# A change to a kernel

A Trainium2 kernel in raw Bass. Each change is traced through the code before it is run; then its result is given, and at the end why.

## The inputs

From the reference program:

~~~python
D_MODEL = 2048
BATCH = 1
SEQ = 256
DEPTH = 1
D_RNN = 2048
N_RNN_BLOCKS = 8
RNN_BLOCK = D_RNN // N_RNN_BLOCKS
CONV_WIDTH = 4
LRU_C = 8.0
N_Q_HEADS = 32
N_KV_HEADS = 4
HEAD_DIM = 64
Q_GROUP = N_Q_HEADS // N_KV_HEADS
WINDOW = 128
ATTN_BLOCK = 128
ROPE_THETA = 10000.0
D_FF = 4 * D_MODEL
RMS_EPS = 1e-6
NEG_INF = -1e30
IN_SPLITS = (D_RNN, D_RNN, N_Q_HEADS * HEAD_DIM, N_KV_HEADS * HEAD_DIM, N_KV_HEADS * HEAD_DIM, D_MODEL, D_MODEL)
IN_OFFSETS = tuple(int(o) for o in np.cumsum(IN_SPLITS)[:-1])
D_IN = int(sum(IN_SPLITS))
ATT_HEADS = 8
ATT_QK_DIM = 64
ATT_V_DIM = 2 * ATT_QK_DIM
D_ATT = ATT_HEADS * ATT_V_DIM
D_ATT_QK = ATT_HEADS * 2 * ATT_QK_DIM
Q_BLOCK = 128
D_SSM = D_MODEL // 2
SSM_GROUP = 16
SSM_GROUPS = D_SSM // SSM_GROUP
SSM_STATE = 64
DT_MIN = 1e-3
DT_MAX = 1e-1
IN_SIZES = (D_ATT_QK, D_ATT_QK, D_ATT, D_ATT, D_SSM, D_SSM, D_MODEL, D_MODEL)
N_IN = sum(IN_SIZES)
_drawn_inputs = setup_inputs
def setup_inputs(seed=0):
    out = dict(first_inputs(seed))
    for name, value in second_inputs(seed + 1).items():
        if name != "x":
            out[name + "_2"] = value
    return out
def setup_inputs(seed=0):
    import zlib
    import numpy as np
    out = dict(_drawn_inputs(seed))
    spreads = {}
    factors = {'b_rg_a': 8.0,
     'b_rg_x': 8.0,
     'attn_sinks': 3.726,
     'ln_gain_2': 8.0,
     'q_norm_gain_2': 8.0,
     'k_norm_gain_2': 8.0,
     'lambda_q1_2': 8.0,
     'lambda_k1_2': 8.0,
     'lambda_q2_2': 64.0,
     'lambda_k2_2': 64.0,
     'subln_gain_2': 64.0,
     'ssm_lambda_re_2': 64.0,
     'ssm_lambda_im_2': 64.0,
     'ssm_log_dt_2': 64.0,
     'ssm_b_re_2': 64.0,
     'ssm_b_im_2': 64.0,
     'ssm_c_re_2': 64.0,
     'ssm_c_im_2': 64.0,
     'ssm_d_2': 7.525,
     'w_glu_2': 3.001,
     'b_glu_2': 64.0}
    for name, (base, spread) in spreads.items():
        noise = np.random.default_rng([zlib.crc32(name.encode()), seed]).standard_normal(out[name].shape)
        drawn = base * np.exp(spread * noise) if base else spread * noise
        out[name] = __import__('jax').numpy.asarray(drawn.astype(out[name].dtype))
    for name, factor in factors.items():
        out[name] = (out[name] * factor).astype(out[name].dtype)
    return out
~~~

## The kernel

This version passes the check below. Parts that the changes do not touch are left out, as marked.

~~~python
from contextlib import ExitStack, contextmanager
import numpy as np
import concourse.bass as bass
from concourse import mybir
P = 128
F32 = mybir.dt.float32
F32R = mybir.dt.float32r
I32 = mybir.dt.int32
ALU = mybir.AluOpType
ACT = mybir.ActivationFunctionType
AX = mybir.AxisListType
ds = bass.ds
SEQ, D, DFF = 256, 2048, 8192
TT = SEQ // P
KT = D // P
NC = 512
QPC = NC // P
RING = 4
LEAD = RING - 1
NH = D // NC
# ... lines 21 to 32 left out
        self.eng, self.sem, self.base, self.n, self.at, self.per = eng, sem, 0, 0, None, 0
    def mark(self, ins):
        ins.then_inc(self.sem, 1)
        self.n += 1
        return ins
# ... lines 38 to 47 left out
        self.at, self.per, self.n = i, per, 0
# ... lines 49 to 51 left out
        self.at, self.n = None, 0
FIRST_ROWS = [("norm_mix_pre", 16), ("conv_w", 64), ("conv_b", 16), ("b_rg_a", 16), ("b_rg_x", 16)]
SECOND_ROWS = [("lru_lambda", 16), ("norm_mlp_pre", 16), ("ln_gain_2", 16), ("ssm_d_2", 8), ("b_glu_2", 8),
               ("ssm_lambda_re_2", 32), ("ssm_lambda_im_2", 32)]
def columns(rows):
    at, out = 0, {}
# ... lines 58 to 62 left out
COL1, COL2 = columns(FIRST_ROWS), columns(SECOND_ROWS)
def griffin_block_then_ssm_block(nc, a, inv_freq, out):
    with ExitStack() as ctx:
        def sb(name, shape, dt=F32):
# ... lines 67 to 73 left out
        def sem(name):
            return ctx.enter_context(nc.semaphore(name))
# ... lines 76 to 78 left out
        h_hi = sb("h_hi", [P, KT, SEQ], F32R)
        h_lo = sb("h_lo", [P, KT, SEQ], F32R)
        slab_dg, slab_dgr = two_views("slab_dg", [P, 2 * KT, SEQ])
        slab_d, slab_g = slab_dg[:, 0:KT, :], slab_dg[:, KT:2 * KT, :]
# ... lines 83 to 87 left out
        stg = sb("stg", [P, TT, NC])
        tmp = sb("tmp", [P, TT, NC])
        tmp2 = sb("tmp2", [P, TT, NC])
        pt1 = sb("pt1", [P, P])
        pt2 = sb("pt2", [P, P])
        ident = sb("ident", [P, P])
        cosb = sb("cosb", [P, TT, 32])
        sinb = sb("sinb", [P, TT, 32])
# ... lines 96 to 99 left out
        v_tok = sb("v_tok", [P, TT, SEQ])
        sinks = sb("sinks", [P, 32])
        mask = sb("mask", [P, 3 * P])
        ssq = sb("ssq", [P, TT, NH])
# ... lines 104 to 121 left out
        acc = [ps(f"acc{n}", [P, 2 * NC]) for n in range(2)]
        tps = ps("tps", [P, 2 * NC])
        sides = ps("sides", [P, 2 * NC])
        side = [sides[:, n * NC:(n + 1) * NC] for n in range(2)]
        raw_landed = [sem(f"raw_landed{s}") for s in range(RING)]
        acc_free = [sem(f"acc_free{n}") for n in range(2)]
# ... lines 128 to 136 stand in the diff
        e_lam_ready, lam_ready = sem("e_lam_ready"), sem("lam_ready")
        a_chain, v_chain, g_chain = sem("a_chain"), sem("v_chain"), sem("g_chain")
        sq_ready, ms_ready, rstd_ready = sem("sq_ready"), sem("ms_ready"), sem("rstd_ready")
        x_new, row_ready, row_copied = sem("x_new"), sem("row_ready"), sem("row_copied")
# ... lines 141 to 144 left out
        rgw_landed = [sem(f"rgw_landed{n}") for n in range(2)]
# ... lines 146 to 152 stand in the diff
        f_ready, half_ready, table_ready = sem("f_ready"), sem("half_ready"), sem("table_ready")
# ... lines 154 to 168 left out
        w_in, w_up, w_down = a["w_in"][0], a["w_mlp_up"][0], a["w_mlp_down"][0]
# ... lines 170 to 172 left out
        o_k = 3 * D
# ... lines 174 to 178 left out
        S = KT // 2
        K8 = 8
        PAIR = S + K8 // 2
        U_KV, U_QX = 0, 1
        U_YR = U_QX + 2 * NH
# ... lines 184 to 186 left out
        U_END = U_MLP + 8 * NH
        U_U = U_END
        U_ZS = U_U + 2
        U_Q = U_ZS + 2
        U_GLU = U_Q + 8
# ... lines 192 to 194 left out
        G_U, G_ZS, G_Q, G_GLU = U_U * S, U_ZS * S, U_Q * S, U_GLU * S
# ... lines 196 to 198 left out
        T_K, T_QX = NH, NH + 1
        T_MIX = T_QX + NH
        T_MLP_IN = T_MIX + NH
        T_MLP = T_MLP_IN + NH
        T_N2 = T_MLP + 4 * NH
        T_A = T_N2 + NH
        T_B = T_A + 2 * NH
        H_X, H_MIX, H_MLP_IN, H_MLP = 0, NH, 2 * NH, 3 * NH
# ... lines 207 to 233 left out
        def span(i, stride, const, n=1):
            return slice(const, const + n) if i is None else ds(i * stride + const, n)
        x_tok = slab_i[:, :, :].rearrange("p (t k) c -> p t (k c)", t=TT)
        e_tok = slab_e[:, :, :].rearrange("p (t k) c -> p t (k c)", t=TT)
# ... lines 238 to 251 left out
        rstd, half_rstd = small[:, 6:8], small[:, 10:12]
        row = t_low
        block = ctx.enter_context(nc.Block())
        @block.sync
# ... lines 256 to 274 stand in the diff
                src = weights[k0 * P:(k0 + 2) * P, col]
                sp.dma_start(raw[:, s % RING, :, :], src.rearrange("(t p) n -> p t n", p=P)).then_inc(raw_landed[s % RING], 16)
            def unit(weights, col, g0, k_tiles=KT, k0=0):
                for s in range(k_tiles // 2):
# ... lines 279 to 285 stand in the diff
            with sp.Fori(1, 3) as i:
# ... lines 287 to 325 left out
        def _(pool):
# ... lines 327 to 365 left out
            for n in range(5):
                pool.wait_ge(ms_ready, n + 1)
                pool.tensor_tensor(small[:, 6:8], small[:, 4:6], neg_half[:, 0:2], ALU.pow).then_inc(rstd_ready, 1)
                if n == 0:
# ... lines 370 to 375 left out
                    def normalise(i, c, p):
                        pool.wait_ge(total_ready, lin(i, 4, 4 * c + p + 1))
                        for t, at in ((0, slice(0, P)), (1, slice(P, 3 * P))):
                            r_ = att[:, 2 * p:2 * p + 2, 10 + t:11 + t].broadcast_to([P, 2, at.stop - at.start])
                            ins = pool.tensor_tensor(prob[p][:, :, at], prob[p][:, :, at], r_, ALU.mult)
                            if t == 0:
# ... lines 382 to 388 stand in the diff
                            for p in range(4):
# ... lines 390 to 437 left out
        def tok(bank):
            return bank[:, :].rearrange("p (t n) -> p t n", t=TT)
        def feat(bank):
            return bank[:, :].rearrange("p (k c) -> p k c", c=SEQ)
        def x_bank(c, b):
            if c % 2 == 0:
                return tps[:, b * SEQ:(b + 1) * SEQ]
            return side[b // 2][:, b % 2 * SEQ:(b % 2 + 1) * SEQ]
# ... lines 446 to 465 left out
        def _(act):
            chain = Chain(act, a_chain)
            def settle():
                act.wait_ge(ident_ready, 1)
            def split_hi(i, stride, const, j):
                act.wait_ge(raw_landed[j % RING], lin(i, stride // RING * 16, 16 * ((const + j) // RING + 1)))
                if i is not None or const + j >= RING:
                    act.wait_ge(pe_used, lin(i, stride, const + j - LEAD))
                nc.scalar.activation(w_hi[:, j % RING], raw[:, j % RING], ACT.Copy).then_inc(hi_ready, 1)
            def steps(i, stride, const, hooks=None, subgroups=S, start=0):
                for j in range(start, subgroups):
                    split_hi(i, stride, const, j + LEAD)
                    for f in (hooks or {}).get(j, []):
                        f()
            def unit_over(i, stride, const):
                act.wait_ge(pe_used, lin(i, stride, const + S))
            def evac_hi(dest, t_index, scale=1.0):
                act.wait_ge(tps_ready, t_index)
                settle()
                if isinstance(scale, float):
                    nc.scalar.activation(dest, feat(tps), ACT.Copy, scale=scale).then_inc(tps_hi, 1)
                    return
                for b in range(QPC):
# ... lines 489 to 516 stand in the diff
                nc.scalar.activation(pi2[:, 1, :], pi2[:, 0, :], ACT.Sin, scale=0.5).then_inc(sin_ready, 1)
            def exponentials():
                act.wait_ge(lam_exp, 1)
# ... lines 520 to 532 stand in the diff
                    settle()
                    nc.scalar.activation(k_c[:, :].unsqueeze(1), k_t[:, span(i, 1, c), :], ACT.Copy)
                    nc.scalar.activation(v_c, v_tok[:, :, span(i, 64, 64 * c, 64)], ACT.Copy)
                    nc.scalar.activation(q_c, feat(tps), ACT.Copy).then_inc(tps_free, 1)
                def exps(p):
                    act.wait_ge(neg_ready, lin(i, 4, 4 * c + p + 1))
                    settle()
                    for n in range(2):
# ... lines 541 to 545 left out
                        ins = nc.scalar.activation(prob[p][:, n, P:], prob[p][:, n, P:], ACT.Exp, bias=att[:, h, 3:4],
                                                   accum_out=att[:, h, 5:6])
                    ins.then_inc(exp_ready, 1)
                def pt_copy(p):
                    act.wait_ge(pt_done, lin(i, 4, 4 * c + p + 1))
                    nc.scalar.activation(prob_t[p % 2], turned_p, ACT.Copy).then_inc(pt_copied, 1)
                def y_hi(p):
                    act.wait_ge(pv_done, lin(i, 4, 4 * c + p + 1))
                    settle()
                    nc.scalar.activation(slab_fr[:, span(i, QPC, QPC * c + p), :].rearrange("p o (t c) -> p (o t) c", t=TT),
                                         y_banks, ACT.Copy).then_inc(att_hi, 1)
                places = [(2, q_copy)]
# ... lines 558 to 575 stand in the diff
                if k == 3:
                    act.wait_ge(acc_free[0], c + 2)
# ... lines 578 to 590 left out
            def y_high(c):
                act.wait_ge(y_ready, 2 * c + 2)
                if c == 2:
                    act.wait_ge(conv_ready, NH)
                nc.scalar.activation(slab_er[:, c * QPC:(c + 1) * QPC, :], a4, ACT.Copy).then_inc(y_hi_ready, 1)
            def gates(c):
                act.wait_ge(rg_done, c + 1)
                if c:
                    act.wait_ge(y_ready, 2 * c)
                for m in range(QPC):
                    nc.scalar.activation(r4[:, m, :], tps[:, m * SEQ:(m + 1) * SEQ], ACT.Tanh, scale=0.5,
                                         bias=half_b[:, c * QPC + m:c * QPC + m + 1])
                for m in range(QPC):
                    ins = nc.scalar.activation(i4[:, m, :], side[m // 2][:, m % 2 * SEQ:(m % 2 + 1) * SEQ], ACT.Tanh,
                                               scale=0.5, bias=half_b[:, KT + c * QPC + m:KT + c * QPC + m + 1])
                chain.mark(ins)
            def decays(c):
                chain.wait()
                act.wait_ge(lam_ready, 1)
                for m in range(QPC):
                    s2 = lru[:, 6, c * QPC + m:c * QPC + m + 1]
                    ins = nc.scalar.activation(rec4[:, m, :], r4[:, m, :], ACT.Exp, scale=s2, bias=s2)
                chain.link(ins)
                for m in range(QPC):
                    s2 = lru[:, 7, c * QPC + m:c * QPC + m + 1]
                    ins = nc.scalar.activation(r4[:, m, :], r4[:, m, :], ACT.Tanh, scale=s2, bias=s2)
                ins.then_inc(w_ready, 1)
# ... lines 618 to 630 stand in the diff
                return hooks
# ... lines 632 to 640 stand in the diff
                if n % 2 == 0:
                    unit_over(i, 4 * S, u * S)
                    if n == 2:
# ... lines 644 to 650 stand in the diff
            with act.Fori(0, NH - 1) as i:
# ... lines 652 to 661 left out
            for c in range(NH):
                u = U_OUT + c
                steps(None, 0, u * S, ({3: [lambda: mix_high(None, NH - 1)]}, {5: [s5_trig_]}, None, None)[c])
                unit_over(None, 0, u * S)
                for t in range(TT):
# ... lines 667 to 685 stand in the diff
            act.wait_ge(rstd_ready, 3)
            act.wait_ge(t_ready, 1)
            act.wait_ge(coef_ready, 1)
            with act.Fori(0, NH) as f:
                with chain.loop(f, NH, 32):
# ... lines 691 to 703 left out
                    for n in range(8):
# ... lines 705 to 710 left out
                        if n < 4:
                            unit_over(f, 8 * S, (U_MLP + n) * S)
                            act.wait_ge(stg_ready, f * 4 + (T_MLP + n))
                            for t in range(TT):
                                ins = nc.scalar.activation(tmp[:, t, :], tok(acc[(U_MLP + n) % 2])[:, t, :], ACT.Relu,
                                                           scale=rstd[:, t:t + 1])
# ... lines 717 to 719 left out
            for t in range(TT):
                ins = nc.scalar.activation(slab_d[:, 8 * t:8 * t + 8, :].rearrange("p k c -> p (k c)"), e_tok[:, t, :], ACT.Square,
                                           accum_out=ssq[:, t, 0:1])
            ins.then_inc(sq_ready, 1)
            ln_gain = pt2[:, COL2["ln_gain_2"]:COL2["ln_gain_2"] + KT]
            for c in range(NH):
                if c >= 2:
                    steps(None, 0, G_U, None, c - 1, start=c - 2)
# ... lines 728 to 735 stand in the diff
                for n in range(2):
# ... lines 737 to 852 left out
        def _(dve):
            chain = Chain(dve, v_chain)
            V = nc.vector
            def split_lo(i, stride, const, j):
                dve.wait_ge(hi_ready, lin(i, stride, const + j + 1))
                V.tensor_tensor(w_lo[:, j % RING], raw[:, j % RING], w_hi[:, j % RING].bitcast(F32), ALU.subtract)\
                    .then_inc(lo_ready, 1)
            def steps(i, stride, const, hooks=None, subgroups=S, start=0):
                for j in range(start, subgroups):
                    split_lo(i, stride, const, j + LEAD)
                    for f in (hooks or {}).get(j, []):
                        f()
            def unit_over(i, stride, const):
                dve.wait_ge(pe_used, lin(i, stride, const + S))
            def evac_lo(hi, lo, hi_index, scale=1.0):
                dve.wait_ge(tps_hi, hi_index)
                if isinstance(scale, float):
                    V.scalar_tensor_tensor(lo, feat(tps), scale, hi.bitcast(F32), ALU.mult, ALU.subtract)\
                        .then_inc(tps_free, 1)
                    return
                for b in range(QPC):
                    ins = V.scalar_tensor_tensor(lo[:, b, :], tps[:, b * SEQ:(b + 1) * SEQ], scale[:, b:b + 1],
                                                 hi[:, b, :].bitcast(F32), ALU.mult, ALU.subtract)
                ins.then_inc(tps_free, 1)
            def mean_square(columns, sq_index):
                dve.wait_ge(sq_ready, sq_index)
                if columns > 1:
                    chain.link(V.tensor_reduce(small[:, 8:10], ssq[:, :, 0:columns], AX.X, ALU.add))
                    src = small[:, 8:10]
                else:
                    src = ssq[:, :, 0]
                V.tensor_scalar(small[:, 4:6], src, 1.0 / D, EPS, ALU.mult, ALU.add).then_inc(ms_ready, 1)
            def reduce_angle(x, k, r):
                chain.link(V.tensor_scalar(k, x, 1.0 / TWO_PI, ROUND, ALU.mult, ALU.add))
                chain.link(V.tensor_scalar(k, k, ROUND, None, ALU.subtract))
                chain.link(V.scalar_tensor_tensor(r, k, -PI_A, x, ALU.mult, ALU.add))
# ... lines 889 to 906 stand in the diff
                dve.wait_ge(side_landed, 64)
                chain.mark(V.tensor_copy(small[:, 2:4], small[:, 0:2].bitcast(I32)))
# ... lines 909 to 916 left out
            def cosines_and_lambda():
                dve.wait_ge(sin_ready, 1)
                chain.link(V.tensor_tensor(pi2[:, 4, :], pi2[:, 1, :], pi2[:, 1, :], ALU.mult))
# ... lines 920 to 925 stand in the diff
                log_dt = s5p[:, 10:12, :].rearrange("p a t -> p (a t)").rearrange("p (t h) -> p t h", h=2)
# ... lines 927 to 931 left out
                for g in range(2):
                    chain.mark(V.tensor_reduce(parity[:, g:g + 1], groups[:, :, g, :], AX.XY, ALU.add))
                chain.wait()
# ... lines 935 to 944 stand in the diff
                chain.link(V.reciprocal(s_at, s_at))
# ... lines 946 to 956 left out
            def rotate(bank, heads, t, dest, twice):
# ... lines 958 to 964 left out
                for d in dest:
                    chain.mark(V.tensor_tensor(d[:, :, 0, :], xc[:, :, 0, :], xs[:, :, 1, :], ALU.subtract))
                    ins = V.tensor_tensor(d[:, :, 1, :], xc[:, :, 1, :], xs[:, :, 0, :], ALU.add)
# ... lines 968 to 975 stand in the diff
                ins = rotate(tok(acc[0]), 4, t, [both[:, :, e] for e in range(2)], t == TT - 1)
            ins.then_inc(stg_ready, 1)
            dve.wait_ge(stg_ready, T_K + 1)
            dve.sem_inc(acc_free[0], 1)
# ... lines 980 to 989 left out
            def attention(i, c):
# ... lines 991 to 1000 left out
                def totals(p):
                    of = att[:, 2 * p:2 * p + 2, :]
                    dve.wait_ge(exp_ready, lin(i, 4, 4 * c + p + 1))
                    chain.link(V.tensor_tensor(of[:, :, 8:10], of[:, :, 4:6], of[:, :, 6:8], ALU.add))
                    V.reciprocal(of[:, :, 10:12], of[:, :, 8:10]).then_inc(total_ready, 1)
                def y_lo(p):
# ... lines 1007 to 1009 left out
                    V.tensor_tensor(lo, y_banks, hi.bitcast(F32), ALU.subtract).then_inc(att_out, 1)
                places = []
# ... lines 1012 to 1023 stand in the diff
            reset = keep[:, 1:2, :].broadcast_to([P, QPC, SEQ])
# ... lines 1025 to 1040 left out
            def states(c):
# ... lines 1042 to 1045 left out
                chain.link(V.scalar_tensor_tensor(r4, r4, 0.5, i4, ALU.mult, ALU.mult))
                for m in range(QPC):
# ... lines 1048 to 1054 stand in the diff
                at = slice(c * QPC, (c + 1) * QPC)
                dve.wait_ge(y_hi_ready, c + 1)
                chain.mark(V.tensor_tensor(slab_ir[:, at, :], a4, slab_er[:, at, :].bitcast(F32), ALU.subtract))
            beside_xr, beside_yr = attention(None, NH - 1)
# ... lines 1059 to 1064 stand in the diff
                    for k, at in ((2, 1), (1, 2), (0, 6)):
                        hooks.setdefault(at, []).append(lambda k=k: conv_add(c + 1, k))
                return hooks
# ... lines 1068 to 1073 stand in the diff
                if n % 2:
                    unit_over(i, 4 * S, u * S)
                    dve.wait_ge(acc_free[(u - 1) % 2], lin(i, 2, (u - 1) // 2 + 1))
                    V.scalar_tensor_tensor((tmp2 if n == 1 else tmp)[:, :, :], tmp[:, :, :], 1.0, tok(acc[u % 2]),
                                           ALU.add, ALU.mult).then_inc(acc_free[u % 2], 1)
# ... lines 1079 to 1141 left out
            for c in range(NH):
# ... lines 1143 to 1147 left out
                V.tensor_tensor(e_tok[:, :, at], tok(acc[u % 2]), post[:, 0:1, at].broadcast_to([P, TT, NC]), ALU.mult)\
                    .then_inc(acc_free[u % 2], 1)
            def residual(c, scaled):
                at = slice(c * NC, (c + 1) * NC)
                for t in range(TT):
# ... lines 1153 to 1165 stand in the diff
            dve.wait_ge(rstd_ready, 2)
# ... lines 1167 to 1219 left out
            steps(None, 0, G_U, start=2)
# ... lines 1221 to 1227 stand in the diff
                V.tensor_tensor(u_feat[:, c * QPC:(c + 1) * QPC, :], feat(acc[(U_U + c) % 2]), rows, ALU.mult)\
                    .then_inc(acc_free[(U_U + c) % 2], 1)
# ... lines 1230 to 1396 left out
        def _(pe):
# ... lines 1398 to 1430 left out
            def turn(i, stride, t_index, blocks=QPC):
                pe.wait_ge(stg_ready, lin(i, stride, t_index + 1))
                if i is not None or t_index:
                    pe.wait_ge(tps_free, lin(i, stride, t_index))
                for t in range(TT):
                    for b in range(blocks):
# ... lines 1437 to 1463 stand in the diff
                        pe.wait_ge(tps_free, lin(i, 1, c + T_QX + 1))
# ... lines 1465 to 1489 left out
                for p, at in enumerate(SOFT_AT):
# ... lines 1491 to 1497 stand in the diff
                beside_xr, beside_q = attention(i, 0)
                unit(i, 2 * S, (U_QX + 1) * S, 2, U_QX + 1, h_hi, h_lo, by_feature=True, hooks=beside_xr)
                unit(i, 2 * S, (U_QX + 2) * S, 2, U_QX + 2, h_hi, h_lo, hooks=beside_q)
            beside_xr, beside_yr = attention(None, NH - 1)
# ... lines 1502 to 1532 left out
            for c in range(NH):
                unit(None, 0, (U_OUT + c) * S, 0, U_OUT + c, slab_dr, slab_gr,
                     hooks={5: [lambda: turn(None, 0, T_MIX + NH - 1)]} if c == 0 else None,
                     before={6: [lambda: pe.wait_ge(tps_free, T_MIX + NH)]} if c == 0 else None)
            for c in range(NH):
                turn_x(c, T_MLP_IN, 0)
            pe.wait_ge(tps_free, T_MLP_IN + NH)
            with pe.Fori(0, NH) as f:
                for n in range(8):
                    hooks = {5: [lambda c=n - 1: turn(f, 4, T_MLP + c)]} if 1 <= n <= 4 else None
                    before = {6: [lambda: pe.wait_ge(tps_free, f * 4 + (T_MLP + 4))]} if n == 4 else None
                    hi, lo = (h_hi, h_lo) if n < 4 else (slab_dr, slab_gr)
# ... lines 1545 to 1562 stand in the diff
                    ins = T.transpose(tps[:, n * P:(n + 1) * P], v_tok[:, 0, n * P:(n + 1) * P], ident[:, :])
                ins.then_inc(b_turned, 1)
            def turn_c(c):
                pe.wait_ge(c_ready, c + 1)
                for n in range(2):
                    ins = T.transpose(tps[:, (2 + n) * P:(3 + n) * P], v_tok[:, 1, n * P:(n + 1) * P], ident[:, :])
# ... lines 1569 to 1575 stand in the diff
                    pe.wait_ge(rot_ready, n)
# ... lines 1577 to 1671 left out
~~~

## The check

Each version is built for the chip and then run in the instruction-level simulator with its race detector on. The run must end, and the outputs must be finite and agree with the reference within bounds. A version can fail by a data race, a semaphore race, a deadlock, NaN or inf, wrong values, a read of memory that it has not written, or a refusal by the build. The simulator fills memory that was never written with NaN and refuses most reads of bytes that still belong to an earlier tile.

## Change 1, to the kernel above

~~~diff
--- before.py
+++ after.py
@@ -128,9 +128,11 @@
         hi_ready, lo_ready, pe_used = sem("hi_ready"), sem("lo_ready"), sem("pe_used")
         stg_ready, tps_ready, tps_hi = sem("stg_ready"), sem("tps_ready"), sem("tps_hi")
         tps_free = sem("tps_free")
-        x_landed, rows_landed, side_landed = sem("x_landed"), sem("rows_landed"), sem("side_landed")
+        side_landed = sem("side_landed")
         post_landed, lam_landed, b_landed = sem("post_landed"), sem("lam_landed"), sem("b_landed")
         out_landed = sem("out_landed")
+        x_landed = [sem(f"x_landed{c}") for c in range(NH)]
+        rows_landed = [sem(f"rows_landed{n}") for n in range(2)]
         ident_ready, pt_ready, cols_ready = sem("ident_ready"), sem("pt_ready"), sem("cols_ready")
         mask_ready, mask2_ready, v_ready = sem("mask_ready"), sem("mask2_ready"), sem("v_ready")
         ang_ready, sin_ready, lam_exp = sem("ang_ready"), sem("sin_ready"), sem("lam_exp")
@@ -146,7 +148,7 @@
         conv_ready, rg_done, w_ready = sem("conv_ready"), sem("rg_done"), sem("w_ready")
         xc_read, tap_ready, tap_added = sem("xc_read"), sem("tap_ready"), sem("tap_added")
         d_ready, root_ready, y_ready = sem("d_ready"), sem("root_ready"), sem("y_ready")
-        y_hi_ready = sem("y_hi_ready")
+        y_hi_ready, gelu_ready = sem("y_hi_ready"), sem("gelu_ready")
         z_ready, tanh_ready, zs_ready = sem("z_ready"), sem("tanh_ready"), sem("zs_ready")
         s5_ang, s5_trig, coef_ready = sem("s5_ang"), sem("s5_trig"), sem("coef_ready")
         t_ready, b_bar_ready, k_ready = sem("t_ready"), sem("b_bar_ready"), sem("k_ready")
@@ -256,19 +258,6 @@
         def _(sp):
             x_in = a["x"][0].rearrange("(t p) d -> p t d", p=P)
             x_view = slab_i[:, :, :].rearrange("p (t k) c -> p t (k c)", t=TT)
-            sp.dma_start(x_view, x_in).then_inc(x_landed, 16)
-            for rows, tile in ((FIRST_ROWS, 0), (SECOND_ROWS, 1)):
-                at = 0
-                for name, n in rows:
-                    src = a[name]
-                    if name == "conv_w":
-                        src = src[0].rearrange("w (r c) -> (w r) c", c=P)
-                    elif len(src.shape) == 3:
-                        src = src[0].rearrange("(r g) s -> r (g s)", g=2)
-                    else:
-                        src = src[0].rearrange("(r c) -> r c", c=P)
-                    sp.dma_start(stg[at:at + n, tile, 0:P], src).then_inc(rows_landed, 16)
-                    at += n
             def load(weights, col, k0, g, s):
                 if not isinstance(g, int) or g >= RING:
                     sp.wait_ge(lo_ready, g - LEAD)
@@ -279,7 +268,13 @@
                     load(weights, col, k0 + 2 * s, g0 + s, s)
             def past(i, stride, const):
                 return i * stride + (const - stride)
-            unit(w_in, slice(o_k, o_k + NC), U_KV * S)
+            for c in range(NH):
+                at = slice(c * NC, (c + 1) * NC)
+                sp.dma_start(x_view[:, :, at], x_in[:, :, at]).then_inc(x_landed[c], 16)
+                if c < LEAD:
+                    load(w_in, slice(o_k, o_k + NC), 2 * c, U_KV * S + c, c)
+            for s in range(LEAD, S):
+                load(w_in, slice(o_k, o_k + NC), 2 * s, U_KV * S + s, s)
             with sp.Fori(1, NH + 1) as i:
                 unit(w_in, ds(past(i, NC, o_q), NC), past(i, 2 * S, U_QX * S))
                 unit(w_in, ds(past(i, NC, o_xr), NC), past(i, 2 * S, (U_QX + 1) * S))
@@ -382,7 +377,7 @@
                                 chain.mark(ins)
                         ins.then_inc(norm_ready, 1)
                     load_rg(0)
-                    pool.wait_ge(stg_ready, NH)
+                    pool.wait_ge(tps_ready, NH)
                     load_rg(1)
                     with pool.Fori(0, NH - 1) as i:
                         with chain.loop(i, NH - 1, 4):
@@ -489,28 +484,37 @@
                     ins = nc.scalar.activation(dest[:, b, :], tps[:, b * SEQ:(b + 1) * SEQ], ACT.Copy,
                                                scale=scale[:, b:b + 1])
                 ins.then_inc(tps_hi, 1)
-            act.wait_ge(x_landed, 16)
-            for t in range(TT):
-                ins = nc.scalar.activation(slab_d[:, 8 * t:8 * t + 8, :].rearrange("p k c -> p (k c)"), x_tok[:, t, :], ACT.Square,
-                                           accum_out=ssq[:, t, 0:1])
-            ins.then_inc(sq_ready, 1)
-            act.wait_ge(pt_ready, 1)
-            nc.scalar.activation(pt1[:, :], tps[:, 0:P], ACT.Copy)
-            nc.scalar.activation(pt2[:, :], tps[:, P:2 * P], ACT.Copy).then_inc(cols_ready, 1)
-            def h_chunk(c, t0, col):
-                if c:
-                    act.wait_ge(tps_ready, t0 + c)
+            for rows, tile in ((FIRST_ROWS, 0), (SECOND_ROWS, 1)):
+                at = 0
+                for name, n in rows:
+                    src = a[name]
+                    if name == "conv_w":
+                        src = src[0].rearrange("w (r c) -> (w r) c", c=P)
+                    elif len(src.shape) == 3:
+                        src = src[0].rearrange("(r g) s -> r (g s)", g=2)
+                    else:
+                        src = src[0].rearrange("(r c) -> r c", c=P)
+                    act.dma_start(stg[at:at + n, tile, 0:P], src).then_inc(rows_landed[tile], 16)
+                    at += n
+            def pt_copy_(n):
+                act.wait_ge(pt_ready, n + 1)
+                nc.scalar.activation((pt1, pt2)[n][:, :], acc[1][:, n * NC:n * NC + P], ACT.Copy).then_inc(cols_ready, 1)
+            def x_high(c, t0, col):
+                act.wait_ge(tps_ready, t0 + c + 1)
+                for b in range(QPC):
+                    at = c * QPC + b
+                    ins = nc.scalar.activation(h_hi[:, at, :], x_bank(c, b), ACT.Copy, scale=col[:, at:at + 1])
+                ins.then_inc(tps_hi, 1)
+            def x_squares(c, first_x):
+                if first_x is None:
+                    act.wait_ge(x_landed[c], 16)
+                else:
+                    act.wait_ge(x_new, first_x + c + 1)
                 for t in range(TT):
-                    ins = nc.scalar.activation(stg[:, t, :], x_tok[:, t, c * NC:(c + 1) * NC], ACT.Copy,
-                                               scale=rstd[:, t:t + 1])
-                ins.then_inc(stg_ready, 1)
-                evac_hi(h_hi[:, c * QPC:(c + 1) * QPC, :], t0 + c + 1, col[:, c * QPC:(c + 1) * QPC])
-            def first_unit(t0, const, col, hooks=None):
-                for c in range(NH):
-                    if c >= 2:
-                        steps(None, 0, const, hooks, c - 1, start=c - 2)
-                    h_chunk(c, t0, col)
-                steps(None, 0, const, hooks, start=2)
+                    ins = nc.scalar.activation(e_tok[:, t, c * NC:(c + 1) * NC], x_tok[:, t, c * NC:(c + 1) * NC],
+                                               ACT.Square, accum_out=ssq[:, t, c:c + 1])
+                if c == NH - 1:
+                    ins.then_inc(sq_ready, 1)
             def rotary_sines():
                 act.wait_ge(ang_ready, 1)
                 nc.scalar.activation(sinb[:, :, :], pi2[:, 0, :], ACT.Sin)
@@ -520,13 +524,29 @@
                 nc.scalar.activation(lam4[:, 2:4], lam4[:, 0:2], ACT.Exp)
                 nc.scalar.activation(s5p[:, 2, :], s5p[:, 9, :], ACT.Exp).then_inc(lam_exp, 1)
                 nc.scalar.activation(lru[:, 1, :], lru[:, 0, :], ACT.Exp, scale=-1.0).then_inc(e_lam_ready, 1)
-            for j in range(LEAD):
-                split_hi(None, 0, 0, j)
+            def row_copy(index):
+                act.wait_ge(row_ready, index)
+                nc.scalar.activation(row[:, :], side[0][:, 0:SEQ], ACT.Copy).then_inc(row_copied, 1)
+            mix_gain = pt1[:, COL1["norm_mix_pre"]:COL1["norm_mix_pre"] + KT]
+            pt_copy_(0)
+            act.wait_ge(cols_ready, 1)
+            x_high(0, 0, mix_gain)
+            split_hi(None, 0, 0, 0)
+            split_hi(None, 0, 0, 1)
+            x_high(1, 0, mix_gain)
+            split_hi(None, 0, 0, 2)
+            hooks = {s: [lambda c=s - 1: x_squares(c, None)] for s in range(1, 5)}
+            hooks[2].append(lambda: pt_copy_(1))
+            hooks[5] = [rotary_sines]
+            for c in range(2, NH):
+                x_high(c, 0, mix_gain)
+                steps(None, 0, U_KV * S, hooks, c - 1, start=c - 2)
+            steps(None, 0, U_KV * S, hooks, start=2)
+            unit_over(None, 0, U_KV * S)
             act.wait_ge(rstd_ready, 1)
-            first_unit(0, U_KV * S, pt1[:, COL1["norm_mix_pre"]:COL1["norm_mix_pre"] + KT],
-                       {3: [rotary_sines], 5: [exponentials]})
-            unit_over(None, 0, U_KV * S)
-            nc.scalar.activation(v_tok[:, :, :], tok(acc[0])[:, :, SEQ:2 * SEQ], ACT.Copy).then_inc(v_ready, 1)
+            for t in range(TT):
+                ins = nc.scalar.activation(v_tok[:, t, :], tok(acc[0])[:, t, SEQ:2 * SEQ], ACT.Copy, scale=rstd[:, t:t + 1])
+            ins.then_inc(v_ready, 1)
             def attention(i, c):
                 def q_copy():
                     act.wait_ge(tps_ready, lin(i, 1, c + T_QX + 1))
@@ -558,18 +578,13 @@
                 for p, at in enumerate(SOFT_AT):
                     places += [(at + 1, lambda p=p: exps(p)), (Y_ATT_AT[p] - 1, lambda p=p: pt_copy(p)), (Y_ATT_AT[p], lambda p=p: y_hi(p))]
                 return placed(places, S, 2)[0]
-            def xr_out(i, c):
-                unit_over(i, 2 * S, (U_QX + 1 + 2 * c) * S)
-                settle()
-                nc.scalar.activation(slab_d[:, span(i, QPC, QPC * c, QPC), :], feat(acc[0]), ACT.Copy).then_inc(acc_free[0], 1)
             def k_copy():
                 act.wait_ge(tps_ready, T_K + 1)
                 nc.scalar.activation(k_t[:, :, :], feat(tps), ACT.Copy).then_inc(tps_free, 1)
-            steps(None, 0, U_QX * S, {5: [k_copy]})
+            steps(None, 0, U_QX * S, {1: [exponentials], 3: [lambda: row_copy(1)], 5: [k_copy]})
             with act.Fori(0, NH - 1) as i:
                 beside_xr, beside_q = attention(i, 0)
                 steps(i, 2 * S, (U_QX + 1) * S, beside_xr)
-                beside_q[0] = [lambda: xr_out(i, 0)] + beside_q.get(0, [])
                 steps(i, 2 * S, (U_QX + 2) * S, beside_q)
             def conv_tap(c, k):
                 late = 3 - k
@@ -618,13 +633,17 @@
             def root(c):
                 act.wait_ge(d_ready, c + 1)
                 nc.scalar.activation(r4, r4, ACT.Sqrt).then_inc(root_ready, 1)
+            def gelu(c):
+                u = U_YR + c
+                act.wait_ge(acc_free[u % 2], u // 2 + 1)
+                at = slice(c * QPC, (c + 1) * QPC)
+                nc.scalar.activation(slab_d[:, at, :], slab_d[:, at, :], ACT.Gelu_apprx_tanh).then_inc(gelu_ready, 1)
             beside_xr, beside_yr = attention(None, NH - 1)
             for n, at in enumerate(CONV0_AT):
                 (beside_xr, beside_yr)[at // S].setdefault(at % S, []).append(lambda n=n: conv_tap(0, 3 - n))
             steps(None, 0, (U_QX + 2 * NH - 1) * S, beside_xr)
-            beside_yr[0] = [lambda: xr_out(None, NH - 1)] + beside_yr.get(0, [])
             def beside_recurrence(c):
-                hooks = {2: [lambda: gates(c)], 3: [lambda: decays(c)], 4: [lambda: root(c)], 7: [lambda: y_high(c)]}
+                hooks = {0: [lambda: gelu(c)], 2: [lambda: gates(c)], 3: [lambda: decays(c)], 4: [lambda: root(c)], 7: [lambda: y_high(c)]}
                 if c < NH - 1:
                     for k, at in ((3, 0), (2, 0), (1, 1), (0, 5)):
                         hooks.setdefault(at, []).append(lambda k=k: conv_tap(c + 1, k))
@@ -632,9 +651,6 @@
             for c in range(NH):
                 u = U_YR + c
                 steps(None, 0, u * S, beside_recurrence(c - 1) if c else beside_yr)
-                unit_over(None, 0, u * S)
-                nc.scalar.activation(slab_d[:, c * QPC:(c + 1) * QPC, :], feat(acc[u % 2]), ACT.Gelu_apprx_tanh)\
-                    .then_inc(acc_free[u % 2], 1)
             def mix_unit(i, c, n, hooks=None):
                 u = U_MIX + 4 * c + n
                 steps(i, 4 * S, u * S, hooks)
@@ -644,7 +660,9 @@
                         act.wait_ge(acc_free[(u - 1) % 2], lin(i, 2, (u - 1) // 2 + 1))
                     else:
                         act.wait_ge(stg_ready, lin(i, 1, T_MIX + c))
-                    nc.scalar.activation(tmp[:, :, :], tok(acc[u % 2]), ACT.Tanh, scale=0.5).then_inc(acc_free[u % 2], 1)
+                    for t in range(TT):
+                        ins = nc.scalar.activation(tmp[:, t, :], tok(acc[u % 2])[:, t, :], ACT.Tanh, scale=half_rstd[:, t:t + 1])
+                    ins.then_inc(acc_free[u % 2], 1)
             def mix_high(i, c):
                 evac_hi(slab_dr[:, span(i, QPC, QPC * c, QPC), :], lin(i, 1, T_MIX + c + 1), 0.5)
             mix_unit(None, 0, 0, beside_recurrence(NH - 1))
@@ -667,19 +685,6 @@
                     ins = nc.scalar.activation((tmp, tmp2)[c % 2][:, t, :], tok(acc[u % 2])[:, t, :], ACT.Square,
                                                accum_out=ssq[:, t, c:c + 1])
                 ins.then_inc(sq_ready, 1)
-            def x_high(c, t0, col):
-                act.wait_ge(tps_ready, t0 + c + 1)
-                for b in range(QPC):
-                    at = c * QPC + b
-                    ins = nc.scalar.activation(h_hi[:, at, :], x_bank(c, b), ACT.Copy, scale=col[:, at:at + 1])
-                ins.then_inc(tps_hi, 1)
-            def x_squares(c, first_x):
-                act.wait_ge(x_new, first_x + c + 1)
-                for t in range(TT):
-                    ins = nc.scalar.activation(e_tok[:, t, c * NC:(c + 1) * NC], x_tok[:, t, c * NC:(c + 1) * NC],
-                                               ACT.Square, accum_out=ssq[:, t, c:c + 1])
-                if c == NH - 1:
-                    ins.then_inc(sq_ready, 1)
             for c in range(NH):
                 x_high(c, T_MLP_IN, pt2[:, COL2["norm_mlp_pre"]:COL2["norm_mlp_pre"] + KT])
                 x_squares(c, 0)
@@ -728,8 +733,7 @@
                 x_high(c, T_N2, ln_gain)
                 x_squares(c, NH)
             steps(None, 0, G_U, start=2)
-            act.wait_ge(row_ready, 1)
-            nc.scalar.activation(row[:, :], side[0][:, 0:SEQ], ACT.Copy).then_inc(row_copied, 1)
+            row_copy(2)
             def b_blocks(c):
                 if c == 0:
                     act.wait_ge(b_bar_ready, 1)
@@ -889,18 +893,15 @@
                 chain.link(V.scalar_tensor_tensor(r, k, -PI_B, r, ALU.mult, ALU.add))
                 chain.link(V.scalar_tensor_tensor(r, k, -PI_C, r, ALU.mult, ALU.add))
                 return V.tensor_scalar(r, r, SAFE_PI, -SAFE_PI, ALU.min, ALU.max)
-            mean_square(1, 1)
-            for j in range(LEAD):
-                split_lo(None, 0, 0, j)
-            def first_unit(hi_index, const, col, hooks=None):
-                for c in range(NH):
-                    if c >= 2:
-                        steps(None, 0, const, hooks, c - 1, start=c - 2)
-                    at = slice(c * QPC, (c + 1) * QPC)
-                    evac_lo(h_hi[:, at, :], h_lo[:, at, :], hi_index + c, col[:, at])
-                steps(None, 0, const, hooks, start=2)
+            def x_low(c, hi_index, col):
+                dve.wait_ge(tps_hi, hi_index + c + 1)
+                for b in range(QPC):
+                    at = c * QPC + b
+                    ins = V.scalar_tensor_tensor(h_lo[:, at, :], x_bank(c, b), col[:, at:at + 1],
+                                                 h_hi[:, at, :].bitcast(F32), ALU.mult, ALU.subtract)
+                ins.then_inc(tps_free, 1)
             def rotary_angles():
-                dve.wait_ge(cols_ready, 1)
+                dve.wait_ge(cols_ready, 2)
                 lam = pt2[:, COL2["lru_lambda"]:COL2["lru_lambda"] + KT]
                 chain.link(V.tensor_scalar(lru[:, 2, :], lam, -1.0, None, ALU.mult))
                 chain.link(V.tensor_tensor(lru[:, 0, :], lam, lru[:, 2, :], ALU.max))
@@ -920,6 +921,11 @@
                 chain.link(V.tensor_scalar(cosb[:, :, :].rearrange("p t f -> p (t f)"), pi2[:, 4, :], -2.0, 1.0,
                                            ALU.mult, ALU.add))
                 chain.mark(V.tensor_scalar(neg_sinks, sinks[:, :], -1.0, None, ALU.mult))
+                dve.wait_ge(rstd_ready, 1)
+                chain.mark(V.tensor_scalar(half_rstd, rstd, 0.5, None, ALU.mult))
+                for t in range(TT):
+                    for b in (cosb, sinb):
+                        chain.mark(V.tensor_scalar(b[:, t, :], b[:, t, :], rstd[:, t:t + 1], None, ALU.mult))
                 dve.wait_ge(lam_landed, 160)
                 chain.mark(V.tensor_scalar(half_glu[:, :], pt2[:, COL2["b_glu_2"]:COL2["b_glu_2"] + 8], 0.5, None, ALU.mult))
                 chain.mark(V.tensor_scalar(sub_gain[:, :], sub_gain[:, :], 0.5 * (1.0 - 0.2), None, ALU.mult))
@@ -935,10 +941,10 @@
                 for n in range(2):
                     ins = V.tensor_reduce(lam4[:, n:n + 1], lam_rows[:, 2 * n, :], AX.X, ALU.add)
                 ins.then_inc(lam_exp, 1)
+            def softplus():
                 dve.wait_ge(lam_exp, 2)
                 chain.link(V.tensor_tensor(lam4[:, 4:5], lam4[:, 3:4], lam4[:, 2:3], ALU.subtract))
                 chain.link(V.tensor_scalar(lam4[:, 6:7], lam4[:, 4:5], 0.2, None, ALU.subtract))
-            def softplus():
                 dve.wait_ge(e_lam_ready, 1)
                 e_lam, s_at, s_sq, poly = lru[:, 1, :], lru[:, 3, :], lru[:, 4, :], lru[:, 5, :]
                 chain.link(V.tensor_scalar(s_at, e_lam, 2.0, None, ALU.add))
@@ -968,8 +974,19 @@
                     if d is not dest[-1] or not twice:
                         chain.mark(ins)
                 return ins
-            first_unit(H_X + 1, U_KV * S, pt1[:, COL1["norm_mix_pre"]:COL1["norm_mix_pre"] + KT],
-                       {3: [rotary_angles], 4: [cosines_and_lambda], 6: [softplus]})
+            mix_gain = pt1[:, COL1["norm_mix_pre"]:COL1["norm_mix_pre"] + KT]
+            dve.wait_ge(cols_ready, 1)
+            x_low(0, H_X, mix_gain)
+            split_lo(None, 0, 0, 0)
+            split_lo(None, 0, 0, 1)
+            x_low(1, H_X, mix_gain)
+            split_lo(None, 0, 0, 2)
+            hooks = {3: [rotary_angles], 5: [lambda: mean_square(NH, 1)], 6: [cosines_and_lambda]}
+            for c in range(2, NH):
+                x_low(c, H_X, mix_gain)
+                steps(None, 0, U_KV * S, hooks, c - 1, start=c - 2)
+            steps(None, 0, U_KV * S, hooks, start=2)
+            dve.sem_inc(stg_ready, NH)
             dve.wait_ge(v_ready, 1)
             for t in range(TT):
                 both = stg[:, t, :].rearrange("p (h e u f) -> p h e u f", e=2, u=2, f=32)
@@ -1012,12 +1029,18 @@
                 for p, at in enumerate(SOFT_AT):
                     places += [(at, lambda p=p: soft(p)), (at + 2, lambda p=p: totals(p)), (Y_ATT_AT[p], lambda p=p: y_lo(p))]
                 return placed(places, S, 2)[0]
-            steps(None, 0, U_QX * S)
+            def xr_out(i, c):
+                unit_over(i, 2 * S, (U_QX + 1 + 2 * c) * S)
+                rows_ = row[:, :].unsqueeze(1).broadcast_to([P, QPC, SEQ])
+                dve.wait_ge(row_copied, 1)
+                V.tensor_tensor(slab_d[:, span(i, QPC, QPC * c, QPC), :], feat(acc[0]), rows_, ALU.mult).then_inc(acc_free[0], 1)
+            steps(None, 0, U_QX * S, {2: [softplus]})
             rotate_q(None, 0)
             with dve.Fori(0, NH - 1) as i:
                 with chain.loop(i, NH - 1, 19):
                     beside_xr, beside_q = attention(i, 0)
                     steps(i, 2 * S, (U_QX + 1) * S, beside_xr)
+                    beside_q[0] = [lambda: xr_out(i, 0)] + beside_q.get(0, [])
                     steps(i, 2 * S, (U_QX + 2) * S, beside_q)
                     rotate_q(i, 1)
             no_reset = keep[:, 0:1, :].broadcast_to([P, QPC, SEQ])
@@ -1048,7 +1071,7 @@
                     ins = V.tensor_tensor_scan(rec4[:, m, :], a4[:, m, :], r4[:, m, :], 0.0, ALU.mult, ALU.add)
                 ins.then_inc(y_ready, 1)
             def y_product(c):
-                dve.wait_ge(acc_free[(U_YR + c) % 2], (U_YR + c) // 2 + 1)
+                dve.wait_ge(gelu_ready, c + 1)
                 dve.wait_ge(y_ready, 2 * c + 1)
                 V.tensor_tensor(a4, slab_d[:, c * QPC:(c + 1) * QPC, :], rec4, ALU.mult).then_inc(y_ready, 1)
             def y_low(c):
@@ -1059,6 +1082,7 @@
             for n, at in enumerate(CONV0_AT[1:]):
                 (beside_xr, beside_yr)[(at + 1) // S].setdefault((at + 1) % S, []).append(lambda n=n: conv_add(0, 2 - n))
             steps(None, 0, (U_QX + 2 * NH - 1) * S, beside_xr)
+            beside_yr[0] = [lambda: xr_out(None, NH - 1)] + beside_yr.get(0, [])
             def beside_recurrence(c):
                 hooks = {3: [lambda: decay(c)], 5: [lambda: states(c)], 6: [lambda: y_product(c)], 7: [lambda: y_low(c)]}
                 if c < NH - 1:
@@ -1068,6 +1092,9 @@
             for c in range(NH):
                 u = U_YR + c
                 steps(None, 0, u * S, beside_recurrence(c - 1) if c else beside_yr)
+                unit_over(None, 0, u * S)
+                rows_ = row[:, :].unsqueeze(1).broadcast_to([P, QPC, SEQ])
+                V.tensor_tensor(slab_d[:, c * QPC:(c + 1) * QPC, :], feat(acc[u % 2]), rows_, ALU.mult).then_inc(acc_free[u % 2], 1)
             def mix_unit(i, c, n, hooks=None):
                 u = U_MIX + 4 * c + n
                 steps(i, 4 * S, u * S, hooks)
@@ -1153,13 +1180,6 @@
                     ins = V.scalar_tensor_tensor(x_tok[:, t, at], scaled[:, t, at], rstd[:, t:t + 1], x_tok[:, t, at],
                                                  ALU.mult, ALU.add)
                 ins.then_inc(x_new, 1)
-            def x_low(c, hi_index, col):
-                dve.wait_ge(tps_hi, hi_index + c + 1)
-                for b in range(QPC):
-                    at = c * QPC + b
-                    ins = V.scalar_tensor_tensor(h_lo[:, at, :], x_bank(c, b), col[:, at:at + 1],
-                                                 h_hi[:, at, :].bitcast(F32), ALU.mult, ALU.subtract)
-                ins.then_inc(tps_free, 1)
             dve.wait_ge(acc_free[0], U_MLP // 2 + 1)
             dve.wait_ge(acc_free[1], U_MLP // 2)
             mean_square(NH, 5)
@@ -1221,7 +1241,7 @@
             dve.wait_ge(rstd_ready, 5)
             V.tensor_scalar(half_rstd, rstd, 0.5, None, ALU.mult)
             dve.sem_inc(stg_ready, NH)
-            dve.wait_ge(row_copied, 1)
+            dve.wait_ge(row_copied, 2)
             rows = row[:, :].unsqueeze(1).broadcast_to([P, QPC, SEQ])
             def u_out(c):
                 unit_over(None, 0, G_U + c * S)
@@ -1437,27 +1457,38 @@
                         ins = T.transpose(tps[:, b * SEQ + t * P:b * SEQ + (t + 1) * P], stg[:, t, b * P:(b + 1) * P],
                                           ident[:, :])
                 ins.then_inc(tps_ready, 1)
-            def chunks_as_they_come(t0):
-                def of(c):
-                    pe.wait_ge(tps_free, t0 + c + 1)
-                    if c < NH - 1:
-                        turn(None, 0, t0 + c + 1)
-                return {2 * c: [lambda c=c: of(c)] for c in range(NH)}
             def turn_x(c, t0, first_x):
-                pe.wait_ge(x_new, first_x + c + 1)
-                pe.wait_ge(tps_free, t0 + max(c - 1, 0))
+                if first_x is None:
+                    pe.wait_ge(x_landed[c], 16)
+                else:
+                    pe.wait_ge(x_new, first_x + c + 1)
+                if t0 or c >= 2:
+                    pe.wait_ge(tps_free, t0 + max(c - 1, 0))
                 for t in range(TT):
                     for b in range(QPC):
                         ins = T.transpose(x_bank(c, b)[:, t * P:(t + 1) * P],
                                           x_tok[:, t, c * NC + b * P:c * NC + (b + 1) * P], ident[:, :])
                 ins.then_inc(tps_ready, 1)
             pe.wait_ge(ident_ready, 1)
-            pe.wait_ge(rows_landed, 16 * (len(FIRST_ROWS) + len(SECOND_ROWS)))
-            T.transpose(tps[:, 0:P], stg[:, 0, 0:P], ident[:, :])
-            T.transpose(tps[:, P:2 * P], stg[:, 1, 0:P], ident[:, :]).then_inc(pt_ready, 1)
-            pe.wait_ge(cols_ready, 1)
-            turn(None, 0, 0)
-            unit(None, 0, U_KV * S, 0, U_KV, h_hi, h_lo, before=chunks_as_they_come(0))
+            def turn_rows(n):
+                pe.wait_ge(rows_landed[n], 16 * len((FIRST_ROWS, SECOND_ROWS)[n]))
+                T.transpose(acc[1][:, n * NC:n * NC + P], stg[:, n, 0:P], ident[:, :]).then_inc(pt_ready, 1)
+            def x_as_it_comes(c, t0, first_x):
+                pe.wait_ge(tps_free, t0 + c + 1)
+                if c < NH - 2:
+                    turn_x(c + 2, t0, first_x)
+            def rstd_row(index):
+                pe.wait_ge(rstd_ready, index)
+                for t in range(TT):
+                    ins = T.matmul(side[0][:, t * P:(t + 1) * P], rstd[:, t:t + 1].broadcast_to([P, P]), ident[:, :],
+                                   start=True, stop=True)
+                ins.then_inc(row_ready, 1)
+            turn_rows(0)
+            for c in range(2):
+                turn_x(c, 0, None)
+            unit(None, 0, U_KV * S, 0, U_KV, h_hi, h_lo, hooks={4: [lambda: turn_rows(1)]},
+                 before={2 * c: [lambda c=c: x_as_it_comes(c, 0, None)] for c in range(NH)})
+            pe.wait_ge(cols_ready, 2)
             def attention(i, c):
                 def scores(p):
                     if p == 0:
@@ -1491,7 +1522,7 @@
                     places += [(SCORES_AT[p], lambda p=p: scores(p)), (TURN_P_AT[p], lambda p=p: turn_p(p)),
                                (TURN_P_AT[p] + 2, lambda p=p: by_v(p))]
                 return placed(places, KT, 2)[0]
-            unit(None, 0, U_QX * S, 0, U_QX, h_hi, h_lo, hooks={9: [lambda: turn(None, 0, T_K)]})
+            unit(None, 0, U_QX * S, 0, U_QX, h_hi, h_lo, hooks={5: [lambda: rstd_row(1)], 9: [lambda: turn(None, 0, T_K)]})
             pe.wait_ge(tps_free, T_K + 1)
             pe.wait_ge(mask_ready, 1)
             with pe.Fori(0, NH - 1) as i:
@@ -1545,18 +1576,8 @@
                     unit(f, 8 * S, (U_MLP + n) * S, 8, U_MLP + n, hi, lo, hooks=hooks, before=before)
             for c in range(2):
                 turn_x(c, T_N2, NH)
-            def x_as_it_comes(c):
-                pe.wait_ge(tps_free, T_N2 + c + 1)
-                if c < NH - 2:
-                    turn_x(c + 2, T_N2, NH)
-            def rstd_row():
-                pe.wait_ge(rstd_ready, 5)
-                for t in range(TT):
-                    ins = T.matmul(side[0][:, t * P:(t + 1) * P], rstd[:, t:t + 1].broadcast_to([P, P]), ident[:, :],
-                                   start=True, stop=True)
-                ins.then_inc(row_ready, 1)
-            unit(None, 0, G_U, 0, U_U, h_hi, h_lo, by_feature=True, hooks={14: [rstd_row]},
-                 before={2 * c: [lambda c=c: x_as_it_comes(c)] for c in range(NH)})
+            unit(None, 0, G_U, 0, U_U, h_hi, h_lo, by_feature=True, hooks={14: [lambda: rstd_row(5)]},
+                 before={2 * c: [lambda c=c: x_as_it_comes(c, T_N2, NH)] for c in range(NH)})
             def turn_b(c):
                 pe.wait_ge(b_ready, c + 1)
                 for n in range(2):
@@ -1569,7 +1590,7 @@
                 ins.then_inc(c_turned, 1)
             def bu_pair(n):
                 if n == 0:
-                    pe.wait_ge(row_copied, 1)
+                    pe.wait_ge(row_copied, 2)
                 if n % 4 == 0:
                     pe.wait_ge(b_copied, n // 4 + 1)
                 if n >= 2:
~~~

### Trace

1. The diff, in order.
- Semaphores: `x_landed` becomes four, `rows_landed` two, and `gelu_ready` is added.
- Sync: x arrives in four column chunks between the first weight loads. The row loads move to the ACT queue.
- Pool: the wait before `load_rg(1)` changes from `stg_ready >= NH` to `tps_ready >= NH`.
- ACT: the squares move into the first unit, with `e_tok` as dump. `pt_copy_` reads `acc[1]`, `x_high` scales raw x by the gain, v is scaled by rstd, and `row_copy`, `gelu` and the mix tanh with `half_rstd` appear.
- DVE: `x_low`, cos and sin times rstd, `half_rstd`, `xr_out`, and the yr evacuation.
- PE: `turn_rows`, `turn_x` from landed x, and `rstd_row(1)` in `side[0]`.

2. Landing counts. FIRST_ROWS has 5 entries and SECOND_ROWS 7, so `rows_landed[0]` reaches 80 and `rows_landed[1]` reaches 112. `16 * len(...)` asks for exactly these. Each `x_landed[c]` carries one DMA and is awaited at 16, the full count that the Trainium skill's DMA page requires. Closed.

3. Row transposes. `turn_rows(0)` writes acc[1] columns 0:128 and `turn_rows(1)` writes columns 512:640, one bank each. U_KV = 0 uses acc[0]. U_QX = 1 uses acc[1], after `pe.wait_ge(cols_ready, 2)`. `stg` is rewritten by the DVE rotation after `v_ready`, which follows `pe_used >= 8`, later than the second transpose. Closed.

4. First-unit counts. `turn_x` 0 to 3 brings `tps_ready` to 4, `x_high` brings `tps_hi` to 4, and `x_low` brings `tps_free` to 4. `turn_x(2)` reuses tps after `tps_free >= 1` and `turn_x(3)` reuses the side banks after 2. Then `sem_inc(stg_ready, 4)` plus the rotation gives 5, as `turn(None, 0, 4)` wants, and `k_copy` makes `tps_free` 5. The counts agree.

5. Is there a cycle in the first unit? ACT step 2 waits for `pt_ready` 2, which PE gives in its hook 4, needing weight subgroups already split and x chunk 1. DVE step 3 needs `cols_ready` 2 from ACT step 2. ACT step 5 needs `ang_ready` from DVE step 3. DVE step 5 needs `sq_ready` from ACT step 4. DVE step 6 needs `sin_ready` and Pool's rstd. Each edge points to an earlier step, so no cycle appears.

6. Rstd algebra. q and k get rstd through cos and sin, v through the ACT scale, xr and yr through the row, and the mix tanh through `half_rstd`. DVE waits for `rstd_ready` 1 before scaling, and `chain.wait()` follows the marks. The values are consistent.

7. `side[0]` with `rstd_row(1)`. Chunk 3 in the side banks was released by `tps_free` 4. ACT's `row_copy(1)` at step 3 precedes `k_copy` at step 5 in its FIFO, and PE waits for `tps_free` 5 before attention. Closed.

8. `xr_out` on DVE against `conv_tap` on ACT. Tap k == 3 waits for `acc_free[0] >= c + 2`. DVE's `sem_inc` gives 1 and `xr_out(c)` gives c + 2, so for c = 3 the wait is 5. The cross-engine read is covered by that existing line.

9. yr evacuation and gelu. u = 9 gives `acc_free[1]` 4 + 1 = 5 = 9//2 + 1. u = 10 gives `acc_free[0]` 6, and u = 12 gives 7. `gelu(c)` waits for these and `y_product` waits for `gelu_ready` c + 1. The DVE write over slab_d chunk c follows its `conv_add(c, 0)`, which comes after the ACT tap; the tap wait itself lies in left-out lines.

10. `row` is `t_low`, now live from U_QX until U_YR + 3. Whether another writer touches `t_low` in that span lies in left-out lines. This stays open.

11. The Pool wait. Before: `pool.wait_ge(stg_ready, NH)` meant ACT had written the fourth normalised chunk to stg. Which buffer does that release? It does not release stg, because PE had still to turn it. What had finished is every read of `x_tok`, both squares and normalisation. `x_tok` is slab_i, whose later use as `slab_ir` for `y_low` shows that x does not stay there through the first block. So the wait reads as the guard for a load over x.

12. After: `tps_ready >= 4` says only that PE has transposed all four chunks. Where do ACT's squares stand? ACT runs `x_high(2)`, step 0, then `x_high(3)`, whose wait is `tps_ready >= 4`, and only then steps 1 to 4, where hooks call `x_squares(0)` to `x_squares(3)`. Each reads `x_tok[:, t, c * NC:(c + 1) * NC]`. All four reads come after the very value that lets Pool issue `load_rg(1)`. Nothing printed orders that DMA after the squares: `sq_ready` is awaited by DVE, and Pool's rstd block waits for `ms_ready`. Pool's wait on `ms_ready` 1 stands before `load_rg(0)` in the printed loop (`for n in range(5)`, `if n == 0`).

13. Correction to step 12. The `n == 0` branch comes after `pool.wait_ge(ms_ready, n + 1)` and the pow, and the rg loads stand inside that branch. With n = 0 Pool first waits for `ms_ready` 1, which DVE gives in `mean_square(NH, 1)` after `sq_ready` 1, incremented by the last square of chunk 3. ACT is in order, so all four squares are complete. Thus `load_rg(0)` and `load_rg(1)` both follow every ACT read of x, and `tps_ready >= 4` covers PE's reads. The suspicion closes on `pool.wait_ge(ms_ready, n + 1)`. The same wait covers the new dump in `e_tok` against `load_rg(0)`, should its target be slab_e.

14. Remaining users of the first phase. The `e_tok` dump is new early traffic in slab_e. No printed access names slab_e between the dump and `y_high`, and ACT's own later writes there come after `act.wait_ge(rstd_ready, 1)`, which follows the squares. `half_rstd` is written once before the mix tanh, and ACT has passed many later DVE increments by then. `lam_exp` goes 1 from DVE, then 2 from ACT at U_QX step 1, and `softplus` waits for it at step 2 on DVE. Closed.

15. Weighing. The riskiest new access is the late squares of x against the rg load, closed by `pool.wait_ge(ms_ready, n + 1)`. The one open place is the lifetime of `t_low`, where a race would be the form of failure. The printed counts all agree, so the forecast is a pass.

Verdict before the run: it passes the check (chance of passing: 77 in 100).

### Result

The version passed the check.

## Why change 1 passed

A near version failed with a data race:

~~~text
RaceCondition: Single-core race (core 0)
READ(pt1) without proper synchronization with prior op WRITE(pt1) which is Activation instruction #13, but this READ is only synchronized with Activation instructions through #0.
Prior Instruction I-2268 : ACT Activation wait:S[pt_ready]>=1 out=[dt.float32@pt1_set:[[128, 128], [1, 128]]] in=[dt.float32@acc1_set:[[1024, 128], [1, 128]], 0, 1, 0] func=ActivationFunctionType.Copy  update:S[cols_ready]++1
Current Instruction I-2270 : ACT Activation wait:S[tps_ready]>=1 out=[dt.float32r@h_hi_set:[[4096, 128], [1, 256]]] in=[dt.float32@tps_set:[[1024, 128], [1, 256]], 0, dt.float32@pt1_set:[[128, 128], [1, 1]], 0] func=ActivationFunctionType.Copy 
~~~

From that version to this one:

~~~diff
--- before.py
+++ after.py
@@ -530,4 +530,5 @@
             mix_gain = pt1[:, COL1["norm_mix_pre"]:COL1["norm_mix_pre"] + KT]
             pt_copy_(0)
+            act.wait_ge(cols_ready, 1)
             x_high(0, 0, mix_gain)
             split_hi(None, 0, 0, 0)
~~~

The easiest place to break was ACT's first use of `pt1`. `pt_copy_(0)` writes it, and the next activation, `x_high(0, 0, mix_gain)`, reads its columns as the per-partition `scale`. Between them stands `act.wait_ge(cols_ready, 1)`. Only `pt_copy_(0)` can have raised `cols_ready` by then, because `pt_copy_(1)` is issued later by the same engine.

The near version lacks exactly that line. Its message names WRITE(pt1) by I-2268, whose update is `S[cols_ready]++1`, and READ(pt1) by I-2270, which waits only for `tps_ready>=1`. `turn_x(0, 0, None)` gives that value after `x_landed[0]` and `ident_ready`, with no dependence on the copy.

Before the change PE held `pe.wait_ge(cols_ready, 1)` ahead of `turn(None, 0, 0)`, so ACT's wait on `tps_ready` in `evac_hi` carried the order. The change moves PE's wait to 2 and puts it after the first unit.

The deciding rule, that ACT's own order does not cover a read after its own write, comes from the message. The Trainium skill's VectorE page supports it: a ScalarE accumulator output used as the next op's `scale` was measured stale. An ordinary activation output in that role is not run there; harm on the chip is likely.

The trace in hindsight. No step decided the real case: none mentions `pt1` or ACT's `act.wait_ge(cols_ready, 1)`. Step 3 quotes only PE's wait for 2.

Step 12, "Nothing printed orders that DMA after the squares": false. `pool.wait_ge(ms_ready, n + 1)` does, through `mean_square(NH, 1)` and `sq_ready`, as step 13 corrects.

Step 15, "The riskiest new access is the late squares": false; it is the `scale` read of `pt1`. "The one open place" is false too, since that read was never examined.

The counts in steps 2, 4, 8 and 9 recompute. Steps 5, 9, 10, 11, 13 and 14 lean partly on left-out lines: PE's hook order, the chunk 0 taps, writers of `t_low`, the target of `load_rg` and early users of slab_e. The pass settles those doubts in the simulator only.

To carry over. When a change removes or moves another engine's wait ahead of a transpose, check whether an engine that writes a per-partition scale and reads it in its next activation had its order through that wait, and look for a direct semaphore wait in its place.
